# A change to a kernel

A Trainium2 kernel in Tile. Each change is traced through the code before it is run; then its result is given, and at the end why.

## The inputs

From the reference program:

~~~python
D_MODEL = 1024
BATCH = 1
SEQ = 256
DEPTH = 1
N_ATTN_HEADS = 8
ATTN_HEAD_DIM = 64
KV_LATENT = 256
N_IDX_HEADS = 8
IDX_HEAD_DIM = 32
TOPK_MAX = 256
Q_BLOCK = 128
N_RWKV_HEADS = 8
RWKV_HEAD_DIM = 64
DECAY_LORA = 64
AAA_LORA = 64
GATE_LORA = 160
N_GROUPS = 4
EXPERTS_PER_GROUP = 8
N_EXPERTS = N_GROUPS * EXPERTS_PER_GROUP
D_EXPERT = 512
TOP_K_EXPERTS = 2
NORM_EPS = 1e-6
GN_EPS = 64e-5
ATTN_W = N_ATTN_HEADS * ATTN_HEAD_DIM
RWKV_W = N_RWKV_HEADS * RWKV_HEAD_DIM
IDX_Q_W = N_IDX_HEADS * IDX_HEAD_DIM
SHIFT_W = 3 * RWKV_W + DECAY_LORA + AAA_LORA + GATE_LORA
IN_SPLITS = (ATTN_W, KV_LATENT, IDX_Q_W, IDX_HEAD_DIM, N_IDX_HEADS, SHIFT_W, D_MODEL, D_MODEL)
IN_W = ATTN_W + KV_LATENT + IDX_Q_W + IDX_HEAD_DIM + N_IDX_HEADS + SHIFT_W + 2 * D_MODEL
kernel_name = "hybrid_dsa_rwkv7_hmoe_block"
~~~

The reference program's inputs, by name, type and shape:

~~~text
x: float32 [1, 256, 1024]
c: float32 [1, 1024]
ada_w: float32 [1, 1024, 6144]
ada_b: float32 [1, 6144]
mix_norm_g: float32 [1, 1024]
w_in: float32 [1, 1024, 4936]
kv_norm_g: float32 [1, 256]
w_kv_up: float32 [1, 256, 1024]
q_norm_g: float32 [1, 64]
k_norm_g: float32 [1, 64]
rwkv_mu: float32 [1, 1824]
rwkv_w0: float32 [1, 512]
rwkv_w2: float32 [1, 64, 512]
rwkv_a0: float32 [1, 512]
rwkv_a2: float32 [1, 64, 512]
rwkv_g2: float32 [1, 160, 512]
rwkv_k_k: float32 [1, 512]
rwkv_k_a: float32 [1, 512]
rwkv_r_k: float32 [1, 8, 64]
rwkv_ln_w: float32 [1, 512]
rwkv_ln_b: float32 [1, 512]
w_branch_attn: float32 [1, 512, 1024]
w_branch_rwkv: float32 [1, 512, 1024]
w_out: float32 [1, 1024, 1024]
moe_norm_g: float32 [1, 1024]
router_group_w: float32 [1, 1024, 4]
router_expert_w: float32 [1, 1024, 32]
router_expert_bias: float32 [1, 32]
expert_w_gate: float32 [1, 32, 1024, 512]
expert_w_up: float32 [1, 32, 1024, 512]
expert_w_down: float32 [1, 32, 512, 1024]
~~~

## The kernel

This version passes the check below. Parts that the changes do not touch are left out, as marked.

~~~python
# ... lines 1 to 3 stand in the diff
import concourse.tile as tile
from concourse import mybir
from concourse.bass import ds
F32 = mybir.dt.float32
F32R = mybir.dt.float32r
I32 = mybir.dt.int32
AF = mybir.ActivationFunctionType
OP = mybir.AluOpType
AX = mybir.AxisListType
PSUM = bass.MemoryType.PSUM
D = 1024
T = 256
H = 8
HD = 64
C = 64
NCH = T // C
# ... lines 20 to 27 left out
for _n, _c in (("c", 8), ("mixg", 8), ("moeg", 8), ("kvg", 2), ("mu", 15), ("w0", 4), ("a0", 4), ("kk", 4),
               ("ka", 4), ("rk", 4), ("lnw", 4), ("lnb", 4), ("qg", 1), ("kg", 1)):
# ... lines 30 to 47 stand in the diff
        lo = -(-lo // self.G)
        hi = self.n if hi is None else hi // self.G
        best = None
        s = lo
        while s < hi:
            if self.used[s]:
                s += 1
                continue
            e = s
# ... lines 57 to 65 stand in the diff
        if best is None:
            return None
# ... lines 68 to 70 left out
    def get(self, *shape, lo=0, hi=None, dtype=None, from_top=True):
        cols = int(np.prod(shape))
        r = self.alloc(cols, lo, hi, from_top)
        if r is None:
            return None
        off, n = r
        ap = self.ap[:, off:off + cols]
        if dtype is not None:
            ap = ap.bitcast(dtype)
        if len(shape) > 1:
            names = " ".join(f"d{i}" for i in range(len(shape)))
            ap = ap.rearrange(f"p ({names}) -> p {names}", **{f"d{i}": s for i, s in enumerate(shape[:-1])})
        self.live[id(ap)] = (off, n, ap)
        return ap
    def parts(self, ap):
        off, n, _ = self.live.pop(id(ap))
# ... lines 87 to 92 left out
    def free(self, *aps):
        for ap in aps:
            off, n, _ = self.live.pop(id(ap))
# ... lines 96 to 102 stand in the diff
    ALL = CFG[2]
    TOT = ALL - 12288
    RING = CFG[0] * 4096
    RHI = RING + CFG[1]
    ctxs = []
    def pool(**k):
        p = tc.tile_pool(**k)
        ctxs.append(p)
        return p.__enter__()
    sb = pool(name="sb", bufs=1)
    pctx = tc.tile_pool(name="psp", bufs=1, space=PSUM)
    psp = pctx.__enter__()
    NB = {"r": 3, "a": 2, "g": 2, "m": 1, "e": 4}
# ... lines 116 to 130 stand in the diff
    def PS(tag=None):
        tag = tag or state["tag"]
        return psp.tile([128, 512], F32, name="ps_" + tag, tag=tag, bufs=NB[tag])
    dbg("@weight_stream", None)
    w_in = I["w_in"][0].rearrange("(k p) n -> p k n", p=128)
    ada = I["ada_w"][0].rearrange("(k p) n -> p k n", p=128)
# ... lines 137 to 165 left out
    W = {}
    def pump():
        while state["next"] < len(loads):
            key, shape, parts = loads[state["next"]]
# ... lines 170 to 174 left out
            for sl, src in parts:
                dst = t if sl is None else t[:, :, sl[0]:sl[1]]
# ... lines 177 to 180 left out
        assert key in W, ("not loaded", key, list(W))
# ... lines 182 to 184 left out
        (A if id(t) in A.live else state["more"]).free(t)
# ... lines 186 to 191 left out
    def pc(name, i=0, n=None):
        o, c = PCOLS[name]
        return par[:, o + i:o + i + (c - i if n is None else n)]
    def load_adab(r):
        t = M(512)
        for g in range(4):
            o = 2048 * r + 512 * g
            nc.sync.dma_start(out=t[32 * g:32 * g + 32, :], in_=I["ada_b"][0:1, o:o + 512].to_broadcast([32, 512]))
        return t
    adab0 = load_adab(0)
# ... lines 202 to 216 left out
    ident = M(128)
    nc.vector.tensor_scalar(ident, ii, 0.0, None, op0=OP.is_equal)
# ... lines 219 to 230 left out
        nc.vector.tensor_scalar(z, src, mul, eps, op0=OP.mult, op1=OP.add)
# ... lines 232 to 234 left out
        for _ in range(3):
# ... lines 236 to 243 left out
        for _ in rsqrt_steps(dst, src, mul, eps, state["nwt"][:, 0:n], state["nwt"][:, 16:16 + n]):
# ... lines 245 to 253 left out
    st = M(2, 2)
# ... lines 255 to 261 left out
    for k2 in range(4):
        ps = PS("rrra"[k2])
        for kk in range(2):
            for a in range(2):
                nc.tensor.transpose(ps[:, kk * 256 + a * 128:kk * 256 + a * 128 + 128],
                                    xh[:, a, (2 * k2 + kk) * 128:(2 * k2 + kk + 1) * 128], ident)
        xps.append(ps)
    A.free(x, xh)
    dbg("@modulation_rows", None)
    def mod_part(ps, r, j):
        w = need(("ada", r, j))
        for kk in range(2):
            k = 2 * j + kk
            for g in range(4):
                nc.tensor.matmul(ps[32 * g:32 * g + 32, :], csb[:, k, :], w[:, kk, 512 * g:512 * g + 512],
                                 start=(k == 0), stop=(k == 7))
        done(("ada", r, j))
    def mod_row(ps, adab):
        row = M(512)
        nc.vector.tensor_add(row, ps, adab)
        A.free(adab)
        return row
    def mod_cols(row, gs):
        ps = PS()
        for b in range(4):
            nc.tensor.transpose(ps[:, 128 * b:128 * b + 128], row[:, 128 * b:128 * b + 128], ident)
        v = ps.rearrange("p (b g s) -> p g b s", b=4, g=4)
# ... lines 289 to 294 left out
    def mod_bcast(o, row, g0, mul):
        for g in range(2):
            ps = PS()
            q = 32 * (g0 + g)
            nc.tensor.matmul(ps, ident[:, q:q + 1].to_broadcast([128, 128]), row, start=True, stop=True)
            nc.scalar.mul(o[:, 512 * g:512 * g + 512], ps, mul)
    state["tag"] = "g"
    psm = PS("m")
    for j in range(4):
        mod_part(psm, 0, j)
    row = mod_row(psm, adab0)
    sh1, s1 = mod_cols(row, (0, 2))
    A.free(row)
    nc.vector.scalar_tensor_tensor(s1, s1, 1.0, pc("mixg"), op0=OP.add, op1=OP.mult)
    xn = MR(8, T)
    xhi = B.get(8, T)
    xlo = B.get(8, T)
# ... lines 312 to 331 left out
        nc.tensor.matmul(ps, l[0], r[0], start=start, stop=False)
        nc.tensor.matmul(ps, l[0], r[1], start=False, stop=False)
        nc.tensor.matmul(ps, l[1], r[0], start=False, stop=stop)
    def proj_cols(key, c0, ps, last=False):
        h, l = split(need(key)[:, :, c0:c0 + 128])
        if last:
# ... lines 338 to 343 stand in the diff
        nc.scalar.mul(dst, ps, omu[:m, i:i + 1])
        nc.vector.scalar_tensor_tensor(dst[:, 1:T], ps[:, 0:T - 1], pc("mu")[:m, i:i + 1], dst[:, 1:T],
                                       op0=OP.mult, op1=OP.add)
    state["tag"] = "a"
    nc.gpsimd.memset(W["wl"][:, :, 328:384], 0.0)
    lo = MR(3, T)
# ... lines 350 to 356 stand in the diff
            shift_mix(lo[0:32, 2, :], ps[0:32, :T], 14, 32)
            nc.scalar.copy(kiw[32:64, :], ps[32:64, :T])
            nc.scalar.copy(kiw[64:72, :], ps[64:72, :T])
    v2 = "p (a t) -> p a t"
    def rwkv():
        def proj(key, i0):
            yield key
            t = MR(4, T)
# ... lines 365 to 375 stand in the diff
        hw = M(2, 4)
        nc.vector.tensor_scalar(hw[:, 0], pc("w0"), 0.5, None, op0=OP.mult)
        nc.vector.tensor_scalar(hw[:, 1], pc("a0"), 0.5, None, op0=OP.mult)
        logd = MR(4, T)
        av = MR(4, T)
        for mp in range(2):
            psb = [PS(), PS()]
            for m in range(2):
                mm = 2 * mp + m
                for base in (0, 64):
# ... lines 386 to 397 stand in the diff
        nc.scalar.activation(lo[:, 1, :], lo[:, 1, :], AF.Tanh, scale=0.5)
        nc.scalar.activation(lo[0:32, 2, :], lo[0:32, 2, :], AF.Tanh, scale=0.5)
        nc.vector.tensor_scalar(lo[:, 1, :], lo[:, 1, :], 0.5, 0.5, op0=OP.mult, op1=OP.add)
        nc.vector.tensor_scalar(lo[0:32, 2, :], lo[0:32, 2, :], 0.5, 0.5, op0=OP.mult, op1=OP.add)
        V_ = yield from proj("wv", 8)
        gv = MR(4, T)
        for mp in range(2):
            ps = PS()
            for m in range(2):
                mm = 2 * mp + m
# ... lines 408 to 426 left out
        nc.scalar.activation(Pi, L, AF.Exp, scale=-1.0)
# ... lines 428 to 431 left out
        rn = MR(4, T)
        for m in range(4):
            nc.gpsimd.tensor_scalar(kk0[:, m, :], K_[:, m, :], pc("kk", m, 1), 0.0, op0=OP.mult, op1=OP.add)
            nc.scalar.activation(rn[:, m, :], K_[:, m, :], AF.Square, scale=pc("kk", m, 1))
        def head_sums(src, half):
# ... lines 437 to 446 stand in the diff
        oka = M(4)
        nc.vector.tensor_scalar(oka, pc("ka"), -1.0, 1.0, op0=OP.mult, op1=OP.add)
        tka = MR(4, T)
        for m in range(4):
            nc.gpsimd.tensor_scalar(tka[:, m, :], av[:, m, :], pc("ka", m, 1), oka[:, m:m + 1], op0=OP.mult, op1=OP.add)
# ... lines 452 to 457 left out
        KR = MR(2, 16, C)
        nc.vector.tensor_mul(BK[0], chv(av), chv(Pi))
        nc.vector.tensor_copy(KR[:, 0, :, 0:1], chv(kk0)[:, :, 0:1])
        nc.vector.tensor_mul(KR[:, 0, :, 1:C], chv(kk0)[:, :, 1:C], chv(Pd)[:, :, 0:C - 1])
        nc.vector.tensor_mul(KR[:, 1], chv(R_), chv(Pd))
        nc.gpsimd.tensor_mul(BK[1], chv(K_), chv(Pi))
# ... lines 464 to 480 stand in the diff
            nc.vector.tensor_scalar(mk[b:b + 64, 1, :], ii[b:b + 64, b:b + 64], 0.0, None, op0=OP.is_ge)
        bm = M(4)
        en = M(2)
        for b in range(4):
            nc.vector.tensor_reduce(bm[:, b:b + 1], ident.rearrange("p (h b s) -> p b h s", h=2, b=4)[:, b], axis=AX.XY,
# ... lines 486 to 492 left out
        i2 = M(C)
        nc.vector.tensor_add(i2, ident[:, 0:64], ident[:, 64:128])
        def scores(S_, o):
            for q in range(4):
                ps = PS()
                for j in range(4):
                    mc = 4 * q + j
# ... lines 500 to 506 left out
        def token_major(dst, src, sign=1.0):
            for q in range(2):
                ps = PS()
                for j in range(4):
                    nc.tensor.transpose(ps[:, 128 * j:128 * j + 128], src[:, 4 * q + j, :], ident)
                for b in range(2):
                    d = dst[64 * b:64 * b + 64, 8 * q:8 * q + 8, :].rearrange("p (j e) t -> p e j t", e=2)
                    for e in range(2):
                        v = ps[64 * e:64 * e + 64].rearrange("p (j b i) -> p b j i", j=4, b=2)[:, b]
                        if e:
                            nc.vector.tensor_scalar(d[:, e], v, sign, None, op0=OP.mult)
                        else:
                            nc.scalar.mul(d[:, e], v, sign)
                yield 0.5
# ... lines 521 to 527 left out
            return ap.rearrange("p (q e) t -> p q (e t)", e=2)
# ... lines 529 to 534 stand in the diff
        for g in range(4):
            r = slice(32 * g, 32 * g + 32)
# ... lines 537 to 543 left out
        X = MR(16, 2, 16)
        nc.gpsimd.memset(X, 0.0)
        Xf = X.rearrange("p j b t -> p b j t")
        for b in range(2):
            nc.gpsimd.memset(X.rearrange("p j b t -> p (j b t)")[:, 16 * b:16 * b + 33 * 15 + 1:33], 1.0)
        tm = MR(2 * 15 * 15)
        for t in range(1, 16):
            tv = tm[:, 0:2 * t * t].rearrange("p (b j s) -> p b j s", b=2, j=t)
            nc.vector.tensor_mul(tv, E[:, t, :, 0:t][:, :, None, :].to_broadcast([128, 2, t, t]), Xf[:, :, 0:t, 0:t])
# ... lines 553 to 564 stand in the diff
            nc.scalar.mul(AK[:, 0, 8 * q:8 * q + 8, :], ps.rearrange(v8, j=8), -1.0)
            yield 1.3
        yield from token_major(AK[:, 1], quads(KR[:, 0]), -1.0)
        k0, KR1 = A.parts(KR)
        A.free(k0)
        yield from token_major(SAB[:, 1], quads(BK[0]))
        Kt = MR(16, C)
# ... lines 572 to 575 left out
        def diagonal_blocks(dst, src):
            t = MR(16, 32)
            nc.vector.transpose(t.rearrange("p a b -> p (a b)"), src.rearrange("p a b c -> p (a b c)"))
            nc.vector.tensor_mul(dst.rearrange("p q (b j) -> p q b j", b=4),
                                 t.rearrange("p j q -> p q j")[:, 0:16, None, :].to_broadcast([128, 16, 4, 16]),
                                 bm[:, None, :, None].to_broadcast([128, 16, 4, 16]))
            A.free(t)
        diagonal_blocks(TN, X)
        X2 = MR(16, 2, 16)
        nc.vector.tensor_copy(X2, X.rearrange("p j b t -> p t b j"))
# ... lines 586 to 603 stand in the diff
            ps = PS()
            for j in range(4):
                for b in (0, 64):
                    r = slice(b, b + 64)
                    nc.tensor.matmul(ps[r, 128 * j:128 * j + 128], LT[r, 4 * q + j, :], AK[r, :, 4 * q + j, :], start=True,
                                     stop=True)
# ... lines 610 to 633 stand in the diff
                for b in (0, 64):
                    r = slice(b, b + 64)
                    o = ps[r, 64 * m:64 * m + 64]
                    nc.tensor.matmul(o, Kt[r, mc, :], Vt[r, mc, :], start=True, stop=False)
                    nc.tensor.matmul(o, SAB[r, 1, mc, :], WU[r, 0, mc, :], start=False, stop=(c == 0))
                    if c:
                        nc.tensor.matmul(o, MS[r, m, c - 1, :], S_[c - 1][r, m, :], start=False, stop=True)
# ... lines 641 to 650 stand in the diff
                    r = slice(b, b + 64)
                    o = psy[m // 2][r, 256 * (m % 2) + 64 * c:256 * (m % 2) + 64 * c + 64]
                    nc.tensor.matmul(o, Vt[r, mc, :], SB1[r, mc, :], start=True, stop=False)
# ... lines 654 to 672 stand in the diff
            yield 0.9
        for q in range(2):
            nc.scalar.activation(sq[:, hf[q], :], sq[:, hf[q], :], AF.Exp, scale=-0.5)
# ... lines 676 to 683 left out
    def attn():
        yield "wkv"
        kvT = M(2, T)
        kvq = M(2, T)
# ... lines 688 to 698 stand in the diff
                nc.tensor.matmul(ps[:, a:a + 1], kvq[:, k, 128 * a:128 * a + 128], ones[:, 0:1], start=(k == 0),
                                 stop=(k == 1))
# ... lines 701 to 711 stand in the diff
        wi = M(2, 8)
        ps = PS()
        for a in range(2):
            nc.tensor.transpose(ps[:, 8 * a:8 * a + 8], kiw[64:72, 128 * a:128 * a + 128], ident[64:72, 64:72])
# ... lines 716 to 718 left out
        DM = M(2, T)
        dist = M(T)
        rl = M(2, T)
        for a in range(2):
# ... lines 723 to 725 left out
            for hp in range(4):
                ps = PS()
                g = 32 * hp
# ... lines 729 to 735 stand in the diff
                    if h == 0:
                        nc.vector.tensor_scalar(sc[:, a, 0:n], rl[:, j, 0:n], wi[:, a, h:h + 1], None, op0=OP.mult)
# ... lines 738 to 749 stand in the diff
            nc.gpsimd.affine_select(DM[:, a, 0:n], DM[:, a, 0:n], pattern=[[-1, n]], compare_op=OP.is_ge, fill=BIG,
                                    base=128 * a, channel_multiplier=1)
        A.free(sc, rl, kiR, qiT, kiw, wi, dist)
        h8 = "p (h d) -> p h d"
        sq = M(512)
        def head_norm(tok, st, g):
            rsqrt(st[:, 1], st[:, 0], 1.0 / HD, 1e-6)
            dst = M(4, T)
            for a in range(2):
                tv = tok[:, a, :].rearrange(h8, h=8)
                nc.vector.tensor_mul(tv, tv, st[:, 1, 8 * a:8 * a + 8][:, :, None].to_broadcast([128, 8, HD]))
                ps = PS()
                for m in range(4):
                    nc.tensor.transpose(ps[:, 128 * m:128 * m + 128], tok[:, a, 128 * m:128 * m + 128], ident)
                nc.scalar.mul(dst[:, :, 128 * a:128 * a + 128], ps.rearrange("p (m t) -> p m t", m=4), pc(g))
# ... lines 765 to 770 stand in the diff
        psq = [PS(), PS()]
        for k2 in range(4):
# ... lines 773 to 775 left out
            for kk in range(2):
                k = 2 * k2 + kk
# ... lines 778 to 854 stand in the diff
    dbg("@gates_branches_mod", None)
    def gates(key, dst):
        yield key
# ... lines 858 to 866 stand in the diff
        rows = []
        for r in range(2):
            adab = load_adab(1 + r)
            psm = PS("m")
            for j in range(2):
                yield ("ada", 1 + r, 2 * j)
                mod_part(psm, 1 + r, 2 * j)
                yield 1.7
                yield from gates(f"wg{2 * r + j}", tr[j] if r else mgd[:, 4 * j:4 * j + 4, :])
                yield ("ada", 1 + r, 2 * j + 1)
                mod_part(psm, 1 + r, 2 * j + 1)
                yield 1.7
            rows.append(mod_row(psm, adab))
        row1, row2 = rows
        sh2, = mod_cols(row1, (2,))
        s2c, = mod_cols(row2, (0,))
        nc.vector.scalar_tensor_tensor(s2c, s2c, 1.0, pc("moeg"), op0=OP.add, op1=OP.mult)
        A.free(cs, csb)
        ps = PS()
        for k in range(8):
            nc.tensor.matmul(ps[:, 0:36], sh2[:, k:k + 1].to_broadcast([128, 128]), wrt[:, k, :], start=(k == 0),
                             stop=(k == 7))
        rb = M(36)
        nc.vector.tensor_copy(rb[:, 0:4], ps[:, 0:4])
        nc.vector.tensor_add(rb[:, 4:36], ps[:, 4:36], ebias)
        nc.vector.tensor_mul(wrt, wrt, s2c[:, :, None].to_broadcast([128, 8, 36]))
        res.update(mgd=mgd, tr=tr, row1=row1, row2=row2, sh2=sh2, s2c=s2c, rb=rb)
# ... lines 894 to 916 stand in the diff
    oh, ol = B.get(4, T), B.get(4, T)
    def branch(key, o_, fin):
        nc.scalar.copy(oh, o_)
        nc.vector.tensor_sub(ol, o_, oh.bitcast(F32))
        A.free(o_)
        for mp in range(4):
# ... lines 923 to 950 left out
    rk = MT(2, 32)
# ... lines 952 to 960 left out
        nc.vector.scalar_tensor_tensor(t, t, 1.0, ps, op0=OP.add, op1=OP.mult)
# ... lines 962 to 969 left out
    for nn in range(2):
# ... lines 971 to 981 left out
        for a in range(2):
# ... lines 983 to 986 left out
            pst = PS("g")
# ... lines 988 to 994 left out
    state["more"] = Arena(pool(name="sb2", bufs=1).tile([128, ALL - TOT], F32, name="more"), ALL - TOT)
# ... lines 996 to 1010 left out
    def route(a):
# ... lines 1012 to 1014 left out
        lg = rt[:, a, 0:36]
# ... lines 1016 to 1045 left out
        psk = PS()
# ... lines 1047 to 1050 left out
        nc.scalar.activation(ex, el, AF.Exp, bias=tiny[:, 4:5])
# ... lines 1052 to 1064 left out
    for _ in zip(route(0), route(1)):
# ... lines 1066 to 1072 left out
    def gather(xg, oh, n):
        for k2 in range(2):
# ... lines 1075 to 1080 left out
            for kk in range(4):
                k = 4 * k2 + kk
                if kk % 2:
                    nc.scalar.activation(xg[:, k, 0:n], ps[:, n * kk:n * kk + n], AF.Identity, scale=s2c[:, k:k + 1],
                                         bias=sh2[:, k:k + 1])
# ... lines 1086 to 1089 left out
        ps = PS()
# ... lines 1091 to 1095 left out
    def gate_up(xg, wg, wu, i):
        ps = PS()
        for k in range(4):
            for g in range(4):
                w, kk = (wg, wu)[g // 2], k + 4 * (g % 2)
                nc.tensor.matmul(ps[32 * g:32 * g + 32, :], xg[:, kk, :], w[:, kk, :], start=(k == 0), stop=(k == 3))
        nc.scalar.copy(GUb[i], ps)
    def hidden(i):
        gu, hT, sg = GUb[i], hTb[i], sgb[i]
        ps = PS()
        for f in range(4):
            nc.tensor.matmul(ps[:, 64 * f:64 * f + 64], gu[:, 128 * f:128 * f + 128], SEL, start=True, stop=True)
        pv = ps[:, 0:256].rearrange("p (f u s) -> p f u s", f=4, u=2)
# ... lines 1109 to 1259 left out
    put("qg", np.tile(np.asarray(inputs["q_norm_g"]).reshape(-1), 2))
# ... lines 1261 to 1266 left out
def kernel(**inputs):
# ... lines 1268 to 1271 left out
    I = {n: nc.dram_tensor(f"in_{n}_dram", a.shape, mybir.dt.from_np(a.dtype), kind="ExternalInput").ap()
# ... lines 1273 to 1278 left out
~~~

## The check

Each version is built for the chip and then run in the instruction-level simulator with its race detector on. The run must end, and the outputs must be finite and agree with the reference within bounds. A version can fail by a data race, a semaphore race, a deadlock, NaN or inf, wrong values, a read of memory that it has not written, or a refusal by the build. The simulator fills memory that was never written with NaN and refuses most reads of bytes that still belong to an earlier tile. Tile gives a tile its slot at its first write; tiles of one tag take their slots in the order in which the code first writes them, while other ready work may be reordered; a deadlock over slots is found when the kernel is built. The race detector takes semaphore waits and drains, with what follows from them, as order. Queue order serves between TensorE's matmuls and transposes, except in the row-tile case below; on another engine it does not order a compute instruction's write after an earlier compute instruction's read, whatever the distance. It also counts as data races, when nothing orders them, two engines on one PSUM bank and 32-partition quadrant, reads included; two matmuls from different row tiles of one tiling mode into one bank and quadrant; and two Pool instructions in which different Q7 cores both read or both write the same 16 partitions, the cores being counted from each operand's start partition. A wait on an engine's compute instruction covers its earlier compute instructions. Most reads of SBUF or PSUM bytes last written under another tensor's name are refused, padding included.

## Change 1, to the kernel above

~~~diff
--- before.py
+++ after.py
@@ -1,3 +1,4 @@
+import contextlib
 import math
 import numpy as np
 import concourse.bass as bass
@@ -30,18 +31,22 @@
     PCOLS[_n] = (_o, _c)
     _o += _c
 NP = _o
-CFG = (2, 18688, 52736)
-RATE = (1.0, 1.0, 1.0)
-PRIO = (0, 0, 0)
-START = (0.0, 15.0, 30.0)
+CFG = (3, 13568, 52736)
+RATE = (1.0, 1.0)
+START = (0.0, 25.0, 25.0)
+WARM = 3.0
+INV = 18.0
+SOFT = 3.5
+REST = 12.0
+FORCE = True
 class Arena:
     G = 16
     def __init__(self, ap, cols):
         self.ap = ap
         self.n = cols // self.G
-        self.free_at = np.zeros(self.n, np.int64)
+        self.free_at = np.full(self.n, -1.0e9)
         self.used = np.zeros(self.n, bool)
-        self.clock = 1
+        self.clock = 0.0
         self.live = {}
     def alloc(self, cols, lo=0, hi=None, from_top=True):
         n = -(-cols // self.G)
@@ -57,9 +62,14 @@
             while e < hi and not self.used[e]:
                 e += 1
             if e - s >= n:
-                for at in ((e - n, s) if from_top else range(s, e - n + 1, n)):
-                    m = int(self.free_at[at:at + n].max())
-                    key = ((e - s) if from_top else 0, m)
+                if from_top:
+                    f = self.free_at[s:e]
+                    at_ = {e - n, s} | {int(c) for x in np.flatnonzero(np.diff(f)) + s + 1 for c in (x, x - n) if s <= c <= e - n}
+                else:
+                    at_ = range(s, e - n + 1, n)
+                for at in at_:
+                    m = float(self.free_at[at:at + n].max())
+                    key = (m > self.clock - REST, e - s, at not in (s, e - n), m) if from_top else (m,)
                     if best is None or key < best[0]:
                         best = (key, at)
             s = e
@@ -96,7 +106,7 @@
             g = self.G
             self.used[off // g:(off + n) // g] = False
             self.free_at[off // g:(off + n) // g] = self.clock
-            self.clock += 1
+            self.clock += 1.0e-3
 def layer_kernel(tc, I, out, dbg=None):
     nc = tc.nc
     dbg = dbg or (lambda name, ap: None)
@@ -116,15 +126,17 @@
     A = Arena(sb.tile([128, TOT], F32, name="arena"), TOT)
     fr = tc.tile_pool(name="fr", bufs=1)
     B = Arena(fr.__enter__().tile([128, ALL - TOT], F32R, name="split"), ALL - TOT)
-    state = {"next": 0, "open": False, "tag": "a", "more": None}
+    state = {"t": 0.0, "next": 0, "open": False, "tag": "a", "more": None}
     def MM(lo, hi, shape, dtype=None):
         ap = A.get(*shape, lo=lo, hi=hi, dtype=dtype)
         assert ap is not None, ("arena full", shape)
         return ap
     def MR(*shape, dtype=None):
-        return MM(RING, RHI, shape, dtype)
+        ap = A.get(*shape, lo=RING, hi=RHI, dtype=dtype)
+        return MM(RHI, TOT, shape, dtype) if ap is None else ap
     def M(*shape, dtype=None):
-        return MM(RHI, TOT, shape, dtype)
+        ap = A.get(*shape, lo=RHI, hi=TOT, dtype=dtype)
+        return MM(RING, RHI, shape, dtype) if ap is None else ap
     def MT(*shape, dtype=None):
         ap = A.get(*shape, lo=RHI, hi=TOT, dtype=dtype)
         return MR(*shape, dtype=dtype) if ap is None else ap
@@ -338,6 +350,8 @@
             done(key)
         for k in range(8):
             mm3(ps, (h[:, k, :], l[:, k, :]), (xhi[:, k, :], xlo[:, k, :]), k == 0, k == 7)
+            if k == 3:
+                yield 1.3
     omu = M(15)
     nc.vector.tensor_scalar(omu, pc("mu"), -1.0, 1.0, op0=OP.mult, op1=OP.add)
     def shift_mix(dst, ps, i, m=128):
@@ -350,7 +364,8 @@
     kiw = M(T)
     for m in range(3):
         ps = PS()
-        proj_cols("wl", 128 * m, ps[:, :T], m == 2)
+        for _ in proj_cols("wl", 128 * m, ps[:, :T], m == 2):
+            pass
         if m < 2:
             shift_mix(lo[:, m, :], ps[:, :T], 12 + m)
         else:
@@ -365,11 +380,10 @@
             for mp in range(2):
                 ps = PS()
                 for m in range(2):
-                    proj_cols(key, 128 * (2 * mp + m), ps[:, 256 * m:256 * m + 256], mp + m == 2)
-                    yield 2.6
-                for m in range(2):
                     mm = 2 * mp + m
+                    yield from proj_cols(key, 128 * mm, ps[:, 256 * m:256 * m + 256], mm == 3)
                     shift_mix(t[:, mm, :], ps[:, 256 * m:256 * m + 256], i0 + mm)
+                    yield 1.3
             return t
         K_ = yield from proj("wk", 4)
         nc.scalar.activation(lo[0:64, 0, :], lo[0:64, 0, :], AF.Tanh)
@@ -386,12 +400,12 @@
                     nc.tensor.matmul(psb[base // 64][:, 256 * m:256 * m + 256],
                                      wlora[base:base + 64, 128 * mm:128 * mm + 128], lo[base:base + 64, 0, :], start=True,
                                      stop=True)
-            yield 1.0
             for hb, dst in enumerate((logd, av)):
                 for m in range(2):
                     mm = 2 * mp + m
                     nc.scalar.activation(dst[:, mm, :], psb[hb][:, 256 * m:256 * m + 256], AF.Tanh, scale=0.5,
                                          bias=hw[:, hb, mm:mm + 1])
+            yield 0.9
         ED = -0.5 * math.exp(-0.5)
         nc.vector.tensor_scalar(logd, logd, ED, ED, op0=OP.mult, op1=OP.add)
         nc.vector.tensor_scalar(av, av, 0.5, 0.5, op0=OP.mult, op1=OP.add)
@@ -437,10 +451,11 @@
             ps = PS()
             nc.tensor.matmul(ps, bo1, src[:, 2 * half:2 * half + 2, :], start=True, stop=True)
             return ps
-        pss = [head_sums(rn, hf) for hf in range(2)]
-        yield 1.7
+        yield 0.0, 1.5
         for hf in range(2):
-            nc.vector.tensor_scalar(rn[:, 2 * hf:2 * hf + 2, :], pss[hf].rearrange(v2, a=2), 1e-24, None, op0=OP.max)
+            ps = head_sums(rn, hf)
+            nc.vector.tensor_scalar(rn[:, 2 * hf:2 * hf + 2, :], ps.rearrange(v2, a=2), 1e-24, None, op0=OP.max)
+            yield 0.9
         nc.scalar.activation(rn, rn, AF.Ln)
         nc.scalar.activation(rn, rn, AF.Exp, scale=-0.5)
         R_ = yield from proj("wr", 0)
@@ -464,17 +479,7 @@
         PC = MR(16)
         nc.vector.tensor_copy(PC, chv(Pd)[:, :, C - 1])
         A.free(av, Pi, Pd, kk0)
-        bon = MR(4, T)
-        for m in range(4):
-            nc.vector.scalar_tensor_tensor(bon[:, m, :], R_[:, m, :], pc("rk", m, 1), K_[:, m, :], op0=OP.mult,
-                                           op1=OP.mult)
-        for hf in range(2):
-            ps = head_sums(bon, hf)
-            nc.vector.tensor_mul(bon[:, 2 * hf:2 * hf + 2, :], ps.rearrange(v2, a=2), V_[:, 2 * hf:2 * hf + 2, :])
-            for m in (2 * hf, 2 * hf + 1):
-                nc.gpsimd.tensor_scalar(bon[:, m, :], bon[:, m, :], 1.0, pc("lnb", m, 1), op0=OP.mult, op1=OP.add)
-            yield 0.9
-        A.free(K_, R_)
+        yield 0.0, 3.0
         mk = M(2, C)
         for b in (0, 64):
             nc.vector.tensor_scalar(mk[b:b + 64, 0, :], ii[b:b + 64, b:b + 64], 0.0, None, op0=OP.is_gt)
@@ -529,6 +534,7 @@
         LT = MR(16, C)
         SAB = MR(2, 16, C)
         yield from scores((LT, SAB[:, 0]), 0)
+        t0 = state["t"]
         Dg = MR(16, 32)
         nc.gpsimd.memset(Dg, 0.0)
         Dv = Dg.rearrange("p t q -> p q t")
@@ -553,12 +559,23 @@
             nc.vector.tensor_reduce(Xf[:, :, 0:t, t], tv, axis=AX.X, op=OP.add)
         A.free(E, tm)
         nc.gpsimd.tensor_mul(LT, LT, od[:, None, :].to_broadcast([128, 16, C]))
+        bon = MR(4, T)
+        for m in range(4):
+            nc.vector.scalar_tensor_tensor(bon[:, m, :], R_[:, m, :], pc("rk", m, 1), K_[:, m, :], op0=OP.mult,
+                                           op1=OP.mult)
+        for hf in range(2):
+            ps = head_sums(bon, hf)
+            nc.vector.tensor_mul(bon[:, 2 * hf:2 * hf + 2, :], ps.rearrange(v2, a=2), V_[:, 2 * hf:2 * hf + 2, :])
+            for m in (2 * hf, 2 * hf + 1):
+                nc.gpsimd.tensor_scalar(bon[:, m, :], bon[:, m, :], 1.0, pc("lnb", m, 1), op0=OP.mult, op1=OP.add)
+            yield 0.9
+        A.free(K_, R_)
+        Vt = MR(16, C)
+        yield from token_major(Vt, V_.rearrange("p a (c t) -> p (a c) t", c=2))
+        A.free(V_)
         AK = MR(2, 16, C)
         SB1 = MR(16, C)
         yield from scores((AK[:, 0], SB1), 1)
-        Vt = MR(16, C)
-        yield from token_major(Vt, V_.rearrange("p a (c t) -> p (a c) t", c=2))
-        A.free(V_)
         for q in range(2):
             ps = PS()
             block_mm(ps, AK[:, 0, 8 * q:8 * q + 8, :], Vt[:, 8 * q:8 * q + 8, :])
@@ -586,18 +603,19 @@
         A.free(X)
         diagonal_blocks(TT, X2)
         A.free(X2)
+        yield 0.0, max(0.0, t0 + INV - state["t"])
         hv = [slice(8 * q, 8 * q + 8) for q in range(2)]
         for s in hv:
             ps = PS()
             block_mm(ps, LT[:, s, :], TN[:, s, :])
             nc.scalar.copy(TN[:, s, :], ps.rearrange(v8, j=8))
-            yield 1.3
+            yield 1.3, 0.1
         for r in range(3):
             for s in hv:
                 ps = PS()
                 block_mm(ps, TN[:, s, :], (LT if r else TT)[:, s, :])
                 nc.vector.tensor_sub(LT[:, s, :], TT[:, s, :], ps.rearrange(v8, j=8))
-                yield 1.3
+                yield 1.3, 0.2
         A.free(TN, TT)
         WU = MR(2, 16, C)
         for q in range(4):
@@ -610,24 +628,11 @@
             pv = ps.rearrange("p (j o t) -> p o j t", j=4, o=2)
             nc.scalar.copy(WU[:, 0, 4 * q:4 * q + 4, :], pv[:, 0])
             nc.vector.tensor_copy(WU[:, 1, 4 * q:4 * q + 4, :], pv[:, 1])
-            yield 1.3
+            yield 1.1
         A.free(LT, AK)
-        MS = MR(4, 2, C)
-        for m in range(4):
-            ps = PS()
-            for c in range(1, NCH):
-                for b in (0, 64):
-                    r = slice(b, b + 64)
-                    n = 2 if c < NCH - 1 else 1
-                    nc.tensor.matmul(ps[r, 128 * c:128 * c + 64 * n], WU[r, 1, 4 * m + c, :], SAB[r, 0:n, 4 * m + c, :],
-                                     start=True, stop=True)
-            pv = ps.rearrange("p (c o t) -> p o c t", c=4, o=2)
-            nc.vector.tensor_add(MS[:, m], pv[:, 1, 1:3], i2[:, None, :].to_broadcast([128, 2, C]))
-            nc.vector.tensor_add(KR1[:, 4 * m + 1:4 * m + 4, :], KR1[:, 4 * m + 1:4 * m + 4, :], pv[:, 0, 1:4])
-            yield 1.0
         S_ = []
         pcv = PC.rearrange("p (m c) -> p m c", c=NCH)
-        for c in range(NCH - 1):
+        def next_state(c):
             ps = PS()
             for m in range(4):
                 mc = 4 * m + c
@@ -641,10 +646,7 @@
             S_.append(MR(4, C))
             nc.vector.tensor_mul(S_[c], ps[:, 0:256].rearrange("p (m t) -> p m t", m=4),
                                  pcv[:, :, c:c + 1].to_broadcast([128, 4, C]))
-            yield 1.3
-        oR = MR(4, T)
-        psy = [PS(), PS()]
-        for c in range(NCH):
+        def read_out(c):
             for m in range(4):
                 mc = 4 * m + c
                 for b in (0, 64):
@@ -654,19 +656,47 @@
                     nc.tensor.matmul(o, WU[r, 0, mc, :], SAB[r, 0, mc, :], start=False, stop=(c == 0))
                     if c:
                         nc.tensor.matmul(o, S_[c - 1][r, m, :], KR1[r, mc, :], start=False, stop=True)
-            yield 1.5
+        next_state(0)
+        yield 1.3
+        MS = MR(4, 2, C)
+        for m in range(4):
+            ps = PS()
+            for c in range(1, NCH):
+                for b in (0, 64):
+                    r = slice(b, b + 64)
+                    n = 2 if c < NCH - 1 else 1
+                    nc.tensor.matmul(ps[r, 128 * c:128 * c + 64 * n], WU[r, 1, 4 * m + c, :], SAB[r, 0:n, 4 * m + c, :],
+                                     start=True, stop=True)
+            pv = ps.rearrange("p (c o t) -> p o c t", c=4, o=2)
+            nc.vector.tensor_add(MS[:, m], pv[:, 1, 1:3], i2[:, None, :].to_broadcast([128, 2, C]))
+            nc.vector.tensor_add(KR1[:, 4 * m + 1:4 * m + 4, :], KR1[:, 4 * m + 1:4 * m + 4, :], pv[:, 0, 1:4])
+            yield 1.0
+        next_state(1)
+        yield 1.9
+        oR = MR(4, T)
+        psy = [PS(), PS()]
+        read_out(0)
+        yield 1.3
+        next_state(2)
+        yield 1.9
+        read_out(1)
+        yield 1.9
+        read_out(2)
+        yield 1.9
+        read_out(3)
         A.free(SB1, SAB, WU, KR1, Vt, Kt, MS, PC, *S_)
         dv = MR(4, T)
         sq = MR(4, T)
         hf = [slice(0, 2), slice(2, 4)]
         for q in range(2):
             nc.scalar.copy(dv[:, hf[q], :], psy[q].rearrange(v2, a=2))
+        yield 1.9, 0.8
         for q in range(2):
             ps = head_sums(dv, q)
             nc.vector.scalar_tensor_tensor(dv[:, hf[q], :], ps.rearrange(v2, a=2), -1.0 / HD, dv[:, hf[q], :], op0=OP.mult,
                                            op1=OP.add)
             nc.scalar.activation(sq[:, hf[q], :], dv[:, hf[q], :], AF.Square)
-            yield 0.9
+            yield 0.9, 0.6 * q
         for q in range(2):
             ps = head_sums(sq, q)
             nc.scalar.activation(sq[:, hf[q], :], ps.rearrange(v2, a=2), AF.Ln, scale=1.0 / HD, bias=epc)
@@ -688,11 +718,16 @@
         qiT = M(2, T)
         ps = PS()
         for m in range(2):
-            proj_cols("wkv", 128 * m, ps[:, 256 * m:256 * m + 256])
-            yield 2.6
+            yield from proj_cols("wkv", 128 * m, ps[:, 256 * m:256 * m + 256])
+            yield 1.3
         for m in range(2):
             nc.scalar.mul(kvT[:, m, :], ps[:, 256 * m:256 * m + 256], pc("kvg", m, 1))
         nc.scalar.activation(kvq, ps.rearrange(v2, a=2), AF.Square)
+        ps = PS()
+        for m in range(2):
+            yield from proj_cols("wkv", 256 + 128 * m, ps[:, 256 * m:256 * m + 256], m == 1)
+            nc.scalar.copy(qiT[:, m], ps[:, 256 * m:256 * m + 256])
+            yield 1.3
         ps = PS()
         for a in range(2):
             for k in range(2):
@@ -701,11 +736,6 @@
         kvs = M(2)
         rsqrt(kvs, ps[:, 0:2], 1.0 / KVL, 1e-6)
         A.free(kvq)
-        ps = PS()
-        for m in range(2):
-            proj_cols("wkv", 256 + 128 * m, ps[:, 256 * m:256 * m + 256], m == 1)
-            yield 2.6
-        nc.scalar.copy(qiT, ps.rearrange(v2, a=2))
         kiR = M(T)
         for g in range(4):
             nc.gpsimd.tensor_scalar(kiR[32 * g:32 * g + 32, :], kiw[32:64, :], 1.0, 0.0, op0=OP.mult, op1=OP.add)
@@ -729,7 +759,6 @@
                 for j in range(2):
                     nc.tensor.matmul(ps[:, 256 * j:256 * j + n], qiT[g:g + 32, j, 128 * a:128 * a + 128],
                                      kiR[g:g + 32, 0:n], start=True, stop=True)
-                yield 0.4 + 0.4 * a
                 nc.scalar.activation(rl[:, :, 0:n], ps.rearrange(v2, a=2)[:, :, 0:n], AF.Relu)
                 for j in range(2):
                     h = hp + 4 * j
@@ -738,12 +767,14 @@
                     else:
                         nc.vector.scalar_tensor_tensor(sc[:, a, 0:n], rl[:, j, 0:n], wi[:, a, h:h + 1], sc[:, a, 0:n],
                                                        op0=OP.mult, op1=OP.add)
+                yield 0.4 + 0.4 * a, 0.5
             nc.gpsimd.affine_select(sc[:, a, 0:n], sc[:, a, 0:n], pattern=[[-1, n]], compare_op=OP.is_ge, fill=-BIG,
                                     base=128 * a, channel_multiplier=1)
             mx = M(8)
             for r in range(8):
                 nc.vector.max(mx, sc[:, a, 0:n])
                 nc.vector.match_replace(sc[:, a, 0:n], mx, sc[:, a, 0:n], -3.0e38)
+                yield 0.0, 0.6 + 0.2 * a
             A.free(mx)
             nc.vector.tensor_scalar(DM[:, a, 0:n], sc[:, a, 0:n], -2.0e38, BIG, op0=OP.is_gt, op1=OP.mult)
             nc.vector.tensor_add(DM[:, a, 0:n], DM[:, a, 0:n], dist[:, 0:n])
@@ -765,6 +796,9 @@
                 yield 0.5
             A.free(tok, st)
             return dst
+        def sums(st, a, ps, scale):
+            nc.scalar.activation(sq, ps, AF.Square, scale=scale)
+            nc.vector.tensor_reduce(st[:, 0, 8 * a:8 * a + 8], sq.rearrange(h8, h=8), axis=AX.X, op=OP.add)
         yield "wq"
         qst = M(2, 16)
         qtok = M(2, 512)
@@ -778,77 +812,91 @@
                 for a in range(2):
                     s = slice(128 * a, 128 * a + 128)
                     mm3(psq[a], (xhi[:, k, s], xlo[:, k, s]), (h[:, kk, :], l[:, kk, :]), k == 0, k == 7)
-            yield 2.6
+                if k < 7:
+                    yield 1.3
         for a in range(2):
             nc.scalar.copy(qtok[:, a, :], psq[a])
-            nc.scalar.activation(sq, psq[a], AF.Square)
-            nc.vector.tensor_reduce(qst[:, 0, 8 * a:8 * a + 8], sq.rearrange(h8, h=8), axis=AX.X, op=OP.add)
-        qT = yield from head_norm(qtok, qst, "qg")
+            sums(qst, a, psq[a], 1.0)
+        yield 1.3, 1.0
         yield "kvup"
         kst = M(2, 16)
         ktok = M(2, 512)
         Vtok = M(2, 512)
         wkvup = need("kvup")
-        for a in range(2):
-            s = slice(128 * a, 128 * a + 128)
-            psk = PS()
-            for k in range(2):
-                nc.tensor.matmul(psk, kvT[:, k, s], wkvup[:, k, 0:512], start=(k == 0), stop=(k == 1))
-            nc.scalar.mul(ktok[:, a, :], psk, kvs[:, a:a + 1])
-            nc.scalar.activation(sq, psk, AF.Square, scale=kvs[:, a:a + 1])
-            nc.vector.tensor_reduce(kst[:, 0, 8 * a:8 * a + 8], sq.rearrange(h8, h=8), axis=AX.X, op=OP.add)
-            yield 1.7
-        for a in range(2):
-            s = slice(128 * a, 128 * a + 128)
-            psv = PS()
-            for k in range(2):
-                nc.tensor.matmul(psv, kvT[:, k, s], wkvup[:, k, 512:1024], start=(k == 0), stop=(k == 1))
-            nc.scalar.mul(Vtok[:, a, :], psv, kvs[:, a:a + 1])
-            yield 1.7
+        for o, dst in ((0, ktok), (512, Vtok)):
+            for a in range(2):
+                s = slice(128 * a, 128 * a + 128)
+                ps = PS()
+                for k in range(2):
+                    nc.tensor.matmul(ps, kvT[:, k, s], wkvup[:, k, o:o + 512], start=(k == 0), stop=(k == 1))
+                nc.scalar.mul(dst[:, a, :], ps, kvs[:, a:a + 1])
+                if o == 0:
+                    sums(kst, a, ps, kvs[:, a:a + 1])
+                yield 1.7
         done("kvup")
         A.free(kvT, sq, kvs)
+        qT = yield from head_norm(qtok, qst, "qg")
         kT = yield from head_norm(ktok, kst, "kg")
         dbg("qT", qT)
         dbg("kT", kT)
         dbg("Vtok", Vtok)
         oA = qT
-        for a in range(2):
+        def logits(a, m):
             n = NS[a]
-            for m in range(4):
-                lg = M(2, T)
-                st = M(3, 2)
-                Eb = M(2, T)
+            lg = M(2, T)
+            st = M(3, 2)
+            Eb = M(2, T)
+            ps = PS()
+            for hh in range(2):
+                b = 64 * hh
+                nc.tensor.matmul(ps[:, 256 * hh:256 * hh + n], qT[b:b + 64, m, 128 * a:128 * a + 128], kT[b:b + 64, m, 0:n],
+                                 start=True, stop=True)
+            for hh in range(2):
+                nc.gpsimd.tensor_scalar(Eb[:, hh, 0:n], DM[:, a, 0:n], -8.0 * 2.0 ** -(2 * m + hh + 1), 0.0,
+                                        op0=OP.mult, op1=OP.add)
+                nc.vector.tensor_tensor_reduce(lg[:, hh, 0:n], ps[:, 256 * hh:256 * hh + n], Eb[:, hh, 0:n], -0.125, 3.0e38,
+                                               op0=OP.add, op1=OP.min, accum_out=st[:, 0, hh:hh + 1])
+                nc.scalar.activation(lg[:, hh, 0:n], lg[:, hh, 0:n], AF.Exp, scale=-1.0, bias=st[:, 0, hh:hh + 1],
+                                     accum_out=st[:, 1, hh:hh + 1])
+            nc.vector.reciprocal(st[:, 2, :], st[:, 1, :])
+            for hh in range(2):
+                nc.vector.tensor_scalar(lg[:, hh, 0:n], lg[:, hh, 0:n], st[:, 2, hh:hh + 1], None, op0=OP.mult)
+            A.free(Eb)
+            return lg, st
+        def turned(a, m, lg, st):
+            ps = PS()
+            for s in range(a + 1):
                 for hh in range(2):
-                    b = 64 * hh
-                    ps = PS()
-                    nc.tensor.matmul(ps[:, 0:n], qT[b:b + 64, m, 128 * a:128 * a + 128], kT[b:b + 64, m, 0:n],
-                                     start=True, stop=True)
-                    nc.gpsimd.tensor_scalar(Eb[:, hh, 0:n], DM[:, a, 0:n], -8.0 * 2.0 ** -(2 * m + hh + 1), 0.0,
-                                            op0=OP.mult, op1=OP.add)
-                    nc.vector.tensor_tensor_reduce(lg[:, hh, 0:n], ps[:, 0:n], Eb[:, hh, 0:n], -0.125, 3.0e38, op0=OP.add,
-                                                   op1=OP.min, accum_out=st[:, 0, hh:hh + 1])
-                    nc.scalar.activation(lg[:, hh, 0:n], lg[:, hh, 0:n], AF.Exp, scale=-1.0, bias=st[:, 0, hh:hh + 1],
-                                         accum_out=st[:, 1, hh:hh + 1])
-                yield 0.5
-                nc.vector.reciprocal(st[:, 2, :], st[:, 1, :])
+                    nc.tensor.transpose(ps[:, 256 * s + 128 * hh:256 * s + 128 * hh + 128],
+                                        lg[:, hh, 128 * s:128 * s + 128], ident)
+            pt = M(2, 2, 128)
+            nc.scalar.copy(pt[:, 0:a + 1], ps.rearrange("p (s h t) -> p s h t", s=2, h=2)[:, 0:a + 1])
+            A.free(lg, st)
+            return pt
+        def values(a, m, pt):
+            ps = PS()
+            for s in range(a + 1):
                 for hh in range(2):
-                    nc.vector.tensor_scalar(lg[:, hh, 0:n], lg[:, hh, 0:n], st[:, 2, hh:hh + 1], None, op0=OP.mult)
-                pst = PS()
-                for s in range(a + 1):
-                    for hh in range(2):
-                        nc.tensor.transpose(pst[:, 256 * s + 128 * hh:256 * s + 128 * hh + 128],
-                                            lg[:, hh, 128 * s:128 * s + 128], ident)
-                pt = M(2, 2, 128)
-                nc.scalar.copy(pt[:, 0:a + 1], pst.rearrange("p (s h t) -> p s h t", s=2, h=2)[:, 0:a + 1])
-                ps = PS()
-                for s in range(a + 1):
-                    for hh in range(2):
-                        h = 2 * m + hh
-                        nc.tensor.matmul(ps[64 * hh:64 * hh + 64, 0:128], Vtok[:, s, 64 * h:64 * h + 64], pt[:, s, hh, :],
-                                         start=(s == 0), stop=(s == a))
-                nc.scalar.copy(oA[:, m, 128 * a:128 * a + 128], ps[:, 0:128])
-                A.free(pt, lg, st, Eb)
-                yield 0.7
+                    h = 2 * m + hh
+                    nc.tensor.matmul(ps[64 * hh:64 * hh + 64, 0:128], Vtok[:, s, 64 * h:64 * h + 64], pt[:, s, hh, :],
+                                     start=(s == 0), stop=(s == a))
+            nc.scalar.copy(oA[:, m, 128 * a:128 * a + 128], ps[:, 0:128])
+            A.free(pt)
+        order = [(a, m) for a in range(2) for m in range(4)]
+        lgs = {}
+        pts = {}
+        for i in range(len(order) + 2):
+            t1 = state["t"]
+            if i < len(order):
+                lgs[i] = logits(*order[i])
+                yield 0.45 + 0.4 * order[i][0]
+            if i >= 2:
+                values(*order[i - 2], pts.pop(i - 2))
+                yield 0.4 + 0.4 * order[i - 2][0]
+            if i and i <= len(order):
+                pts[i - 1] = turned(*order[i - 1], *lgs.pop(i - 1))
+                yield 0.25 + 0.2 * order[i - 1][0], 0.6
+            yield 0.0, max(0.0, t1 + SOFT - state["t"])
         A.free(DM, kT, Vtok)
         dbg("oA", oA)
         res["oA"] = oA
@@ -858,9 +906,11 @@
         for mp in range(2):
             ps = PS()
             for m in range(2):
-                proj_cols(key, 128 * (2 * mp + m), ps[:, 256 * m:256 * m + 256], mp + m == 2)
-                yield 2.6
+                yield from proj_cols(key, 128 * (2 * mp + m), ps[:, 256 * m:256 * m + 256], mp + m == 2)
+                if m == 0:
+                    yield 1.3
             nc.scalar.activation(dst[:, 2 * mp:2 * mp + 2, :], ps.rearrange(v2, a=2), AF.Tanh, scale=0.5)
+            yield 1.3
     def gate():
         mgd = MT(8, T)
         tr = [MT(4, T), MT(4, T)]
@@ -894,23 +944,45 @@
     dbg("@the_three_streams_", None)
     res = {}
     cur = {n: (M(48), t) for n, t in (("rwkv", "r"), ("attn", "a"), ("gate", "g"))}
-    todo = {"rwkv": [rwkv(), RATE[0], PRIO[0], 0.0, None], "attn": [attn(), RATE[1], PRIO[1], START[1], None],
-            "gate": [gate(), RATE[2], PRIO[2], START[2], None]}
+    todo = {"rwkv": rwkv(), "attn": attn(), "gate": gate()}
+    ready = dict(zip(todo, START))
+    blocked = dict.fromkeys(todo)
+    spent = {"attn": 0.0, "gate": 0.0}
+    c0 = A.clock + 1.0
+    last = None
+    warm = 0.0
     while todo:
-        go = [n for n in todo if todo[n][4] is None or todo[n][4] in W]
-        n = min(go, key=lambda i: todo[i][3])
+        go = [n for n in todo if blocked[n] is None or blocked[n] in W]
+        t = max(state["t"], min(ready[n] for n in go))
+        can = [n for n in go if ready[n] <= t]
+        n = min(can, key=lambda i: spent.get(i, 0.0) * RATE[i == "gate"] - 1.0e6 * (i == "rwkv"))
+        if "gate" in can and t - warm > WARM:
+            n = "gate"
+        state["t"] = t
+        A.clock = max(A.clock, c0 + t)
         state["nwt"], state["tag"] = cur[n]
-        it, rate, prio = todo[n][:3]
+        it = todo[n]
         dbg("@"+n, None)
-        with tc.high_priority(offset=prio):
+        blocked[n] = None
+        with tc.issue_after(last) if FORCE and last is not None else contextlib.nullcontext():
             c = next(it, "end")
-        todo[n][4] = None
+        ins = nc.cur_bb.bb.instructions
+        for i in range(len(ins) - 1, max(0, len(ins) - 300), -1):
+            if ins[i].engine == mybir.EngineType.PE:
+                last = ins[i]
+                break
         if c == "end":
             del todo[n]
-        elif isinstance(c, float):
-            todo[n][3] += c * rate
+        elif isinstance(c, float) or (isinstance(c, tuple) and isinstance(c[0], float)):
+            pe, lat = c if isinstance(c, tuple) else (c, 0.0)
+            state["t"] = t + pe
+            ready[n] = t + pe + lat
+            if n in spent:
+                spent[n] += pe
+            if n == "gate":
+                warm = t + pe
         else:
-            todo[n][4] = c
+            blocked[n] = c
     oR, oA, mgd, tr, row1, row2, sh2, s2c, rb = (res[n] for n in ("oR", "oA", "mgd", "tr", "row1", "row2", "sh2", "s2c", "rb"))
     state["tag"] = "g"
     dbg("@branches", None)
~~~

### Trace

1. The diff, hunk by hunk.
- Constants: `CFG` goes from (2, 18688, 52736) to (3, 13568, 52736); new pacing constants; `FORCE = True`.
- `Arena`: `free_at` and `clock` become floats; `alloc` tries more positions and a new key.
- `MR` and `M` fall back to each other's range.
- `proj_cols` becomes a generator; all callers iterate it.
- `rwkv`: `shift_mix` and the activations move before their yields; the `bon` block and `Vt` move later; `next_state`, `read_out` and the `MS` loop are interleaved on PSUM tag "r".
- `attn`: the `qiT` projection moves up; `sums` is factored out; `head_norm(qtok, ...)` moves after `A.free(kvT, sq, kvs)`; the head loop splits into `logits`, `turned`, `values` on tag "a". `logits` takes one `PS()` for both heads instead of one per head.
- `gates`: yields move.
- Scheduler loop: new pick rule; `tc.issue_after(last)` queues a turn's TensorE instructions behind `last`, a TensorE instruction traced before that turn.

2. Space. `TOT = 52736 - 12288 = 40448` columns, unchanged, so the pools keep their bytes. `RING` goes from 8192 to 12288 and `RHI` from 26880 to 25856. The `MR` range shrinks from 18688 to 13568 columns and the `M` range grows from 13568 to 14592: together 28160 against 32256. `K_`, `R_` and `V_` (1024 columns each) now live through `scores(..., 0)` and the inversion loop. The fallback lets either range serve. The peak depends on the interleaving and on allocations that are left out, so the total cannot be formed; "arena full" stays a possibility.

3. `Arena.alloc`. Every candidate lies in the free run: `e - n`, `s`, and those filtered by `s <= c <= e - n`. Live regions cannot overlap. Keys within one call have one shape, and the comparison uses `key` alone. Closed.

4. `proj_cols`. The `wl` loop drains it with `for _ in ...: pass`; `proj`, `attn` and `gates` use `yield from`. `mm == 3` equals `mp + m == 2`. In `proj`, `shift_mix` reads columns 0:256 of `ps`, then m = 1 writes 256:512 of the same tile with `start`. That clears bits, not data, and Tile serialises two engines on one bank within a tile. The `h, l` of `split` now live across `yield 1.3` at k = 3; the body of `split` is left out, so whether another stream's `split` can take those bytes is not decided here.

5. Moved `bon` block. It reads `R_`, `K_`, `V_`, all still allocated, since `A.free(K_, R_)` moved with it. `head_sums(bon, hf)` writes `ps`, and `tensor_mul` reads it before the yield. `Vt` is written by `token_major` before `block_mm` reads it, and `A.free(V_)` follows both readers of `V_`.

6. Tag "r", 3 slots, end of `rwkv`. `next_state(0)` has c = 0, so `if c:` skips `MS`, which is not yet defined; `stop=(c == 0)` ends each group. The `MS` loop writes `MS[:, m]` for m = 0..3. `next_state(1)` reads `MS[r, m, 0]` and `S_[0]`. `read_out(0)` first-writes `psy[0]` (m = 0) and `psy[1]` (m = 2): two slots held to the `dv` copies. `next_state(2)` takes the third, released after the `tensor_mul` into `S_[1]`, which waits on nothing later. `read_out(c)` reads `S_[c-1]` for c = 1, 2, 3: all three are appended by then. No slot cycle.

7. `attn` reorder. `kvq` is written by the Square activation before its matmuls and freed after `rsqrt`. `head_norm` as printed does not use `sq`, so running it after `A.free(kvT, sq, kvs)` reads only `qtok`, `qst`. On tag "a", 2 slots: `psq` holds both until the copies and `sums`, which precede the next `PS()`. Each of `logits`, `turned`, `values` issues its tile's readers before it returns.

8. The pipeline, `range(10)`. i = 0: `logits(0,0)`. i = 1: `logits(0,1)`, `turned(0,0)`. i = 2: `logits(0,2)`, `values(0,0)`, `turned(0,1)`. i = 8: `values(order[6])`, `turned(order[7])`. i = 9: `values(order[7])`. Every `pop` finds its key. `oA = qT`: `values(a, m)` overwrites `qT[:, m, 128a:128a+128]`, which only `logits(a, m)` reads, two trips earlier. The aliasing holds.

9. The shared tile in `logits`. Do the two matmuls meet in one bank? `ps` is `[128, 512]` fp32, 2048 bytes a partition, one bank. First trip, (a, m) = (0, 0):
- hh = 0: b = 0, operands `qT[0:64, 0, 0:128]`, `kT[0:64, 0, 0:n]`, output `ps[:, 0:n]`.
- hh = 1: b = 64, operands `qT[64:128, 0, 0:128]`, `kT[64:128, 0, 0:n]`, output `ps[:, 256:256 + n]`.
The Trainium skill, "TensorE: Matmul & The Clock Gate", states that the row tile follows the operands' start partition. These are row tiles 0 and 64, both K = 64 by M = 128, one tiling mode. Both outputs span partitions 0 to 127, all four quadrants of the bank. The columns differ, but the Trainium skill, "PSUM — Partial Sum Buffer", states that two TensorE writes from different row tiles of one mode into one bank and quadrant raise a collision, and that software must synchronise them.

10. What orders them? The loop `for hh in range(2)` issues the two matmuls back to back. The old code called `ps = PS()` inside that loop, which gave each row tile its own bank; that separation went with the rewrite. The second matmul reads `qT` and `kT`, finished by `head_norm` before the first; it has no wait that follows from the first matmul's completion. The readers come in the second `hh` loop, after both. `issue_after` adds NoSync edges, which is queue order, and the check excludes queue order across row tiles. The conflict is there on every call, the first included.

11. The similar places differ. `next_state`, `read_out` and the `MS` loop write `ps[r, ...]` with r matching the operands' half, so row tiles 0 and 64 land in different quadrants. The indexer's j loop uses one `g` for both matmuls. `turned` and `values` use all 128 rows; `values` keeps its two groups in partitions 0:64 and 64:128.

12. Scheduler loop. Tuples such as `("ada", 1 + r, 2 * j)` start with a string and go to `blocked`; `(0.0, 1.5)` starts with a float and counts as time. `go` could be empty if all streams were blocked; `pump` is partly left out. The forced edges point backwards in traced order, and by steps 6 and 7 each slot's release rests on instructions traced earlier, so no cycle shows. `psm` has tag "m" alone.

13. Weighing. Build failures would come first (arena full, empty `go`), but the printed lines leave them only possible, as they do the `split` lifetime. The conflict of steps 9 and 10 is certain on every schedule: row tiles 0 and 64 write one bank in all quadrants with only queue order between them. The forecast is a data race at the first `logits` call.

Verdict before the run: it fails with a data race (chance of passing: 7 in 100).

### Result

The version failed with a data race.

~~~text
PsumBankConflict: PSUM bank conflict (core 0): PE WRITE(ps_a_2310) and the earlier PE WRITE(ps_a_2310) both use PSUM bank 3, partitions 0-31, and nothing orders them: the earlier instruction is PE instruction #1555 and engine PE is only synchronized with PE instructions through #1550. PSUM collision: two Tensor Engine matmuls from different row tiles (stationary operands at SBUF partitions 0 and 64, tiling mode 64x128) write the same PSUM bank quadrant (partitions 0-127 and 0-127) without ordering. The PE array runs different row tiles of one tiling mode concurrently; on trn2 this is NRT error 1004 (PSUM_COLLISION) at 4 or more fp32 columns per matmul and silently wrong sums at 1-2 columns.
Prior Instruction I-2311 :  PE Matmult wait:S[Activation_49]>=136 out=[dt.float32@ps_a_2310_set:[[512, 128], [1, 128]]] in=[dt.float32@arena_61_set+33376:[[40448, 64], [1, 128]], dt.float32@arena_61_set+12288:[[40448, 64], [1, 128]]] start_tensor_calc=True stop_tensor_calc=True tile_size=(64, 128) tile_position=(0, 0) 
Current Instruction I-2312 :  PE Matmult out=[dt.float32@ps_a_2310_set+256:[[512, 128], [1, 128]]] in=[dt.float32@arena_61_set+2622048:[[40448, 64], [1, 128]], dt.float32@arena_61_set+2600960:[[40448, 64], [1, 128]]] start_tensor_calc=True stop_tensor_calc=True tile_size=(64, 128) tile_position=(64, 0)  update:S[PE_49]+=2
~~~

## Trying a fix

Steps 9 and 10 found this fault. Instructions I-2311 and I-2312 are the hh = 0 and hh = 1 matmuls of `logits`, at tile positions (0, 0) and (64, 0), writing one tile, ps_a_2310, in bank 3. Each head needs its own tile again.

~~~diff
--- before.py
+++ after.py
@@ -847,13 +847,12 @@
             st = M(3, 2)
             Eb = M(2, T)
-            ps = PS()
             for hh in range(2):
                 b = 64 * hh
-                nc.tensor.matmul(ps[:, 256 * hh:256 * hh + n], qT[b:b + 64, m, 128 * a:128 * a + 128], kT[b:b + 64, m, 0:n],
+                ps = PS()
+                nc.tensor.matmul(ps[:, 0:n], qT[b:b + 64, m, 128 * a:128 * a + 128], kT[b:b + 64, m, 0:n],
                                  start=True, stop=True)
-            for hh in range(2):
                 nc.gpsimd.tensor_scalar(Eb[:, hh, 0:n], DM[:, a, 0:n], -8.0 * 2.0 ** -(2 * m + hh + 1), 0.0,
                                         op0=OP.mult, op1=OP.add)
-                nc.vector.tensor_tensor_reduce(lg[:, hh, 0:n], ps[:, 256 * hh:256 * hh + n], Eb[:, hh, 0:n], -0.125, 3.0e38,
+                nc.vector.tensor_tensor_reduce(lg[:, hh, 0:n], ps[:, 0:n], Eb[:, hh, 0:n], -0.125, 3.0e38,
                                                op0=OP.add, op1=OP.min, accum_out=st[:, 0, hh:hh + 1])
                 nc.scalar.activation(lg[:, hh, 0:n], lg[:, hh, 0:n], AF.Exp, scale=-1.0, bias=st[:, 0, hh:hh + 1],
~~~

Two live tiles never share a bank, and a reused slot waits for its old tile's reader, which waited for that tile's matmul, so row tiles 0 and 64 are kept apart. Tag "a" has 2 slots; each tile has its `tensor_tensor_reduce` right behind its matmul, so no slot cycle follows. SBUF space is unchanged. The remaining risk is a second fault later in the run, which stopped at this conflict, or wrong values; the other printed row-tile pairs use separate quadrants or banks. Chance of passing: 80 in 100.

The patched version passed the check.

The run confirms that a tile per head ends the conflict and shows no second fault; the patched version was not run on a chip. The patch cures the fault. It gives up the single bank for both heads: each `logits` call again takes two tiles from the two slots of tag "a", so the second head's matmul may wait for a slot. No other printed place needs mending.

## Why change 1 failed

The rule comes from the message and from the Trainium skill, "PSUM — Partial Sum Buffer", which agree: different row tiles of one tiling mode must not write one bank and quadrant unsynchronised, and disjoint columns do not help. Before the change, `ps = PS()` inside the `hh` loop protected these matmuls with a tile per head.

A chip would be harmed: that page reports error 1004 from 4 fp32 columns per matmul, and here there are 128.

The trace in hindsight. The forecast was right. Steps 9 and 10 decided it, with the cause the message reports.

Step 1 is false in "the `bon` block and `Vt` move later": only the `bon` block does, while `Vt` moves ahead of `scores(..., 1)`, which it used to follow. Step 2 misleads in "`K_`, `R_` and `V_` ... now live through": `V_` already did, being freed after `scores(..., 1)`, and is now freed earlier; only `K_` and `R_` live longer. Step 6 is false in "the `tensor_mul` into `S_[1]`" for `next_state(2)`: it writes `S_[2]`. Step 7 is false in "reads only `qtok`, `qst`": `head_norm` also reads `ident` and `pc(g)`, neither freed there.

Steps 2, 4 and 12 rested on left-out lines. The kernel built, which settles "arena full", an empty `go` and slot cycles. The patched version keeps `proj_cols` as it is and passed, so the `split` doubt of step 4 did not show as a fault.

To carry over. When a change hoists a PSUM tile out of a loop so that several matmuls share it, compare the start partitions of their operands and of their outputs. Different row tiles of one tiling mode that write the same quadrant of one bank need separate PSUM tiles, or a wait or an explicit drain between the two writes, even at disjoint columns.
